# A change to a kernel

A Trainium2 kernel in raw Bass. Each change is traced through the code before it is run; then its result is given, and at the end why.

## The inputs

From the reference program:

~~~python
D_MODEL = 1024
BATCH = 1
SEQ = 256
DEPTH = 2
N_A_LAYERS = DEPTH // 2
N_B_LAYERS = DEPTH - N_A_LAYERS
A_CHUNK = 128
A_GROUPS = 8
A_WIDTH = 2 * D_MODEL
A_GROUP_DIM = A_WIDTH // A_GROUPS
B_HEADS = 16
B_HEAD_DIM = D_MODEL // B_HEADS
B_BLOCK = 256
B_TOPK = 3
B_QCHUNK = 32
N_EXPERTS = 64
TOP_K = 8
N_GROUPS = 8
TOPK_GROUPS = 4
EXPERT_DIM = 256
SHARED_DIM = 256
ROUTED_SCALE = 2.5
MOE_ROW_BLOCK = 128
RMS_EPS = 1e-6
LN_EPS = 1e-5
NEG_INF = -1e30
POOL_GROUPS = 4
POOL_GROUP_DIM = 128
POOL_WIDTH = POOL_GROUPS * POOL_GROUP_DIM
POOL_WINDOWS = (2, 4, 8, 16)
LRU_HEADS = 10
LRU_HEAD_DIM = 128
LRU_WIDTH = LRU_HEADS * LRU_HEAD_DIM
CONV_WIDTH = 4
LRU_C = 8.0
D_FF = 2816
EPS = 1e-6
IN_WIDTH = POOL_WIDTH + 2 * LRU_WIDTH + 2 * D_MODEL
_drawn_inputs = setup_inputs
def setup_inputs(seed=0):
    out = dict(first_inputs(seed))
    for name, value in second_inputs(seed + 1).items():
        if name != "x":
            out[name + "_2"] = value
    return out
def setup_inputs(seed=0):
    import zlib
    import numpy as np
    out = dict(_drawn_inputs(seed))
    spreads = {}
    factors = {'norm_mix': 8.0,
     'norm_ffn': 2.809,
     'a_b_in': 8.0,
     'a_ln_g': 8.0,
     'a_ln_b': 8.0,
     'a_b_s': 8.0,
     'kv_norm': 8.0,
     'kv_ada_b': 8.0,
     'norm_ffn1_2': 4.689,
     'norm_mix_2': 3.841,
     'pool_b_2': 54.765,
     'conv_b_2': 3.251,
     'lru_b_a_2': 48.228,
     'lru_b_x_2': 24.067,
     'norm_ffn2_2': 5.632,
     'final_norm_2': 8.777}
    for name, (base, spread) in spreads.items():
        noise = np.random.default_rng([zlib.crc32(name.encode()), seed]).standard_normal(out[name].shape)
        drawn = base * np.exp(spread * noise) if base else spread * noise
        out[name] = __import__('jax').numpy.asarray(drawn.astype(out[name].dtype))
    for name, factor in factors.items():
        out[name] = (out[name] * factor).astype(out[name].dtype)
    return out
~~~

## The kernel

This version passes the check below. Parts that the changes do not touch are left out, as marked.

~~~python
import math
from contextlib import ExitStack
import concourse.bass as bass
from concourse import mybir
F32 = mybir.dt.float32
F32R = mybir.dt.float32r
U32 = mybir.dt.uint32
I32 = mybir.dt.int32
ALU = mybir.AluOpType
ACT = mybir.ActivationFunctionType
AX = mybir.AxisListType
P = 128
D = 1024
K = D // P
S = 256
TT = S // P
W = 256
E = 64
# ... lines 19 to 24 left out
DH = 64
# ... lines 26 to 28 left out
QUARTER = 32
TOPS, MIDS, LOWS = 8, 18, 38
# ... lines 31 to 37 stand in the diff
IN_UNITS, IN_FIRST = 12, 9
LH = 10
# ... lines 40 to 43 left out
UNIT = 2048
RING = 4
SPLIT = 3
GROUPS_PER_TURN = 4
PER_TURN = 3 * GROUPS_PER_TURN
# ... lines 49 to 56 stand in the diff
RMS_EPS = 1e-6
LN_EPS = 1e-5
# ... lines 59 to 68 left out
def moe_units():
# ... lines 70 to 76 left out
    units, order = [], []
    for kind in kinds:
        unit, at = [], 0
# ... lines 80 to 91 left out
MOE, PLACE_OF = moe_units()
# ... lines 93 to 95 left out
BASE_RING = 6
OVER_WIDES = 3
GRANULES = [(blk[1], part, p) for p, unit in enumerate(MOE) for part in range(3) for blk in unit if blk[0] == "base"]
GRANULE_OF = {(e, part): g for g, (e, part, _) in enumerate(GRANULES)}
LANDS = [32 if part < 2 else 16 for _, part, _ in GRANULES]
LAYER_LANDS = [sum(LANDS[i::BASE_RING]) for i in range(BASE_RING)]
assert len(GRANULES) % BASE_RING == 0
# ... lines 103 to 110 stand in the diff
    width = min(w for _, _, _, w in MOE[p])
    return [(i, at, width) for i, (_, _, first, w) in enumerate(MOE[p]) for at in range(first, first + w, width)]
def m_order(m):
    seq = ["rank", "turnr", "index", "g0_3", "prefix", "turnw", "over", "S0"]
    for p in range(NP):
# ... lines 116 to 118 left out
        if m == 0 and p in COLUMN_PAIRS:
            late = [f"ada{COLUMN_PAIRS[p]}"]
        seq += late + fills + [f"T{p}"] + ([f"S{p + 1}"] if p + 1 < NP else [])
    return [f"moe{m}{x}" for x in seq]
class Books:
    def __init__(self):
        self.n = {}
        self.at = {}
    def book(self, what, key, count=1):
        self.at[what, key] = self.n.get(what, 0)
        self.n[what] = self.at[what, key] + count
    def own(self, bk, key, count=1):
        self.book(bk, key, count)
        self.book("own" + bk, key, count)
    def pair(self, key, count, own=True):
        book = self.own if own else self.book
# ... lines 135 to 137 left out
        for bk in "GUBM":
# ... lines 139 to 143 left out
        for bk in "MB":
            self.own(bk, "row_" + key)
    def swiglu(self, key, groups):
        self.book("unit", key, 3 * groups)
        self.book("down", key, groups)
        self.book("G", key, groups)
        self.book("U", key, groups)
        if key.startswith("ffn"):
            self.book("B", "up0_" + key)
def pair_bank(f):
    return "GU"[f % 2]
def scaled_count(n, t, by):
    before = [who for i in sorted(SCALED_BY) if i < n for who in SCALED_BY[i]]
# ... lines 157 to 162 stand in the diff
    b = Books()
    b.norm(0)
    b.own("Y", "ada_first")
    b.book("B", "gm_in1")
    b.own("B", "ws")
    b.own("M", "ws")
    b.book("unit", "gm", GM_UNITS)
    b.book("down", "gm", CHUNK_GROUPS)
    b.book("half", "gm", 3)
# ... lines 172 to 175 left out
    for m in range(2):
# ... lines 177 to 181 left out
        for f, bk in enumerate("UGB"):
# ... lines 183 to 190 left out
        b.own("B", key + "pairs", NP)
        b.book("half", key, 3)
        if m == 0:
            b.norm(2)
            b.book("half", "at", 3)
            b.book("unit", "at", 16)
# ... lines 197 to 202 stand in the diff
    for l in range(LAYERS):
        b.norm(5 + 3 * l)
        b.swiglu(f"ffn1_{l}", FF_UNITS)
        b.book("half", f"ffn1_{l}", 3)
        b.norm(6 + 3 * l)
        b.book("unit", f"mix_{l}", IN_UNITS + 8 + POOL_UNITS + LRU_UNITS + 4)
        b.book("down", f"mix_{l}", 2 + 5 + 4)
        b.pair(f"in_{l}", IN_FIRST, own=False)
        b.book("B", f"in1_{l}")
        for bk in "MB":
# ... lines 213 to 219 left out
        for bk in "GUBM":
            b.book(bk, f"gp_{l}")
            b.book(bk, f"yp_{l}")
        for bk in "GUBM":
# ... lines 224 to 227 left out
        b.book("half", f"ffn2_{l}", 3)
    return b
def swiglu_order(groups):
    order = [("gate", 0), ("up", 0)]
    for n in range(1, groups):
        order += [("gate", n), ("up", n), ("down", n - 1)]
    return order + [("down", groups - 1)]
def arrivals():
    order = [("ada", n) for n in range(ADA_FIRST)]
    for n in range(GM_UNITS):
# ... lines 238 to 243 stand in the diff
    with ExitStack() as ctx:
        place = {}
# ... lines 246 to 249 left out
        def over(name, home, at, shape, dt=F32):
            return nc.alloc_sbuf_tensor_at(name, shape, dt, offset=place[home] + 4 * at)
        def sem(name):
            return ctx.enter_context(nc.semaphore(name))
        ring = sb("ring", [P, RING, UNIT])
        part_hi = sb("part_hi", [P, SPLIT, UNIT], F32R)
        part_lo = sb("part_lo", [P, SPLIT, UNIT], F32R)
        h_hi = sb("h_hi", [P, K, S], F32R)
        h_lo = sb("h_lo", [P, K, S], F32R)
# ... lines 259 to 263 left out
        ident = sb("ident", [P, P])
# ... lines 265 to 274 left out
        before = sb("before", [P, P])
# ... lines 276 to 286 left out
        cact = sb("cact", [P, K])
        adab = sb("adab", [P, 14 * K])
        ada = sb("ada", [P, 14 * K])
# ... lines 290 to 301 left out
        stat = sb("stat", [P, 64])
        nmax = sb("nmax", [P, 2, 16])
        late_col = sb("late_col", [P, K])
        eps = sb("eps", [P, 2])
        bank = {
            "Y": ctx.enter_context(nc.psum_tensor("Y", [P, TT, D], F32)),
            "G": ctx.enter_context(nc.psum_tensor("G", [P, 2, S], F32)),
            "U": ctx.enter_context(nc.psum_tensor("U", [P, 2, S], F32)),
            "B": ctx.enter_context(nc.psum_tensor("B", [P, 2, S], F32)),
            "M": ctx.enter_context(nc.psum_tensor("M", [P, 2, S], F32)),
# ... lines 312 to 378 left out
        q_hi = over("q_hi", "arena", 10240, [P, K, S], F32R)
        q_lo = over("q_lo", "arena", 12288, [P, K, S], F32R)
# ... lines 381 to 396 left out
        wa = area(13888, LH, P)
# ... lines 398 to 403 stand in the diff
        gain_row = area(0, D)
# ... lines 405 to 408 left out
        squares = stat[:, 56:58]
        rms = stat[:, 58:60]
        half_square = stat[:, 62:64]
        def base_home(m):
            r0 = (b.at["unit", f"moe{m}"] + 3 + FIRST) % RING
            turn = [(r0 + i) % RING for i in range(RING)]
            return [("spare", 0), ("ring", turn[0]), ("ring", turn[1]), ("spare", 1), ("ring", turn[2]), ("ring", turn[3])]
        def base_granule(m, g):
            kind, a = base_home(m)[g % BASE_RING]
# ... lines 418 to 434 left out
        landed = [sem(f"landed{i}") for i in range(RING)]
# ... lines 436 to 438 left out
        ada_step = sem("ada_step")
# ... lines 440 to 445 stand in the diff
        rows_ready = sem("rows_ready")
# ... lines 447 to 459 left out
        drained = {n: sem("drained" + n) for n in "YGUBM"}
# ... lines 461 to 524 left out
        root_ready = sem("root_ready")
        dve_step = sem("dve_step")
# ... lines 527 to 533 stand in the diff
        def wait_full(eng, bk, key, i=0):
            eng.wait_ge(filled[bk], i + (b.at["own" + bk, key] + 1))
        def wait_pair_full(eng, key, f):
            wait_full(eng, pair_bank(f), key, f // 2)
        def wait_drained(eng, bk, key, i=0):
            eng.wait_ge(drained[bk], i + (b.at[bk, key] + 1))
        def wait_pair_drained(eng, key, f):
            wait_drained(eng, pair_bank(f), key, f // 2)
        def wait_free(eng, bk, key, i=0):
            n = i + b.at[bk, key]
            if not (isinstance(n, int) and n == 0):
                eng.wait_ge(drained[bk], n)
# ... lines 546 to 562 left out
        for at, name in ((2, "norm_ffn"), (5, "norm_ffn1_2"), (7, "norm_mix_2"), (9, "norm_ffn2_2")):
# ... lines 564 to 575 left out
        def cols(w, at):
            return w.rearrange("(p k) n -> p k n", k=K)[:, :, at:at + W]
        def rows_k(w, q, at):
            return w.rearrange("(p k) n -> p k n", k=K)[:, 2 * q:2 * q + 2, at:at + D]
        def rows_pc(w, n):
            return w[n * W:(n + 1) * W, :].rearrange("(p c) m -> p c m", c=2)
        def rows_cp(w, n):
            return w[n * W:(n + 1) * W, :].rearrange("(c p) m -> p c m", c=2)
        ada_units = [((A["ada_w"][v // 6] if v < 12 else A["kv_ada_w"]), q, (v % 6) * D) for v in VECTORS for q in range(4)]
        def view_a(unit):
            return unit.rearrange("p (k n) -> p k n", k=K)
        def view_b(unit):
            return unit.rearrange("p (c n) -> p c n", c=2)
        @block.sync
# ... lines 590 to 604 stand in the diff
                    eng.wait_ge(ada_step, 7 * (n // 4) + 2 * (n % 4) + 2)
            def wait_eaten(m, g):
                _, part, p = GRANULES[g]
                if part == 0:
                    eng.wait_ge(pair_half, NP * m + p + 1)
                elif part == 1:
                    eng.wait_ge(pair_up, NP * m + p + 1)
                else:
                    wait_full(eng, "B", f"moe{m}pairs", p)
            def load_ada(n):
                at = order.index(("ada", n))
                wait_slot(at)
                w, q, col = ada_units[n]
# ... lines 618 to 633 stand in the diff
                    wait_eaten(*eaten[n])
# ... lines 635 to 643 stand in the diff
                turns = (groups - 2) // GROUPS_PER_TURN
                seq = swiglu_order(groups)
                for p, n in seq[:5]:
                    load((first[p] if n == 0 else part[p][0])(n), part[p][1])
                at = state[0]
                with eng.Fori(0, turns) as i:
                    for j, (p, n) in enumerate(seq[5:5 + PER_TURN]):
                        load(part[p][0](i * GROUPS_PER_TURN + n), part[p][1], at + j, i)
# ... lines 652 to 666 left out
            for m in range(2):
# ... lines 668 to 677 left out
                def wait_place(g):
                    kind, a = home[g % BASE_RING]
                    if g >= BASE_RING:
                        wait_eaten(m, g - BASE_RING)
                    elif kind == "ring":
                        eng.wait_ge(lo_ready, unit0 + [x for x in home if x[0] == "ring"].index((kind, a)))
# ... lines 684 to 686 left out
                def load_granule(g):
                    e, part, _ = GRANULES[g]
# ... lines 689 to 695 left out
                    if part < 2:
                        ks, halves = slice(K // 2 * part, K // 2 * (part + 1)), to.rearrange("p (a k n) -> p a k n", a=2, k=K // 2)
                        for c, w in enumerate((A["moe_w_gate"], A["moe_w_up"])):
                            eng.dma_start(halves[:, c], chosen(w, e, "(p k)")[:, ks, :]).then_inc(landing, 16)
                    else:
                        eng.dma_start(view_b(to), chosen(A["moe_w_down"], e, "(p c)")).then_inc(landing, 16)
                for p in range(NP):
# ... lines 703 to 712 stand in the diff
                        if home[g % BASE_RING] == ("ring", arrival(n)[0]):
# ... lines 714 to 724 stand in the diff
                    dv = down_w.rearrange("(g p c) m -> g p c m", p=P, c=2)
                    swiglu(FF_UNITS, lambda n: gv[n], lambda n: gv[n + FF_UNITS], lambda n: dv[n])
# ... lines 727 to 730 left out
                for n in range(12):
                    load(cols(w, n * W), K)
# ... lines 733 to 747 left out
        def _(eng):
            eng.memset(ident[:], 0.0).then_inc(pool_step, 1)
# ... lines 750 to 756 left out
            for t in range(TT):
                part = mask[:, spans[t]]
# ... lines 759 to 791 left out
            for m in range(LAYERS):
                def load_over(j, to, src, landing):
                    index = bass.IndirectOffsetOnAxis(ap=over_row[:, m, j:j + 1], axis=0)
# ... lines 795 to 802 left out
                def load_over_down(j):
                    if j >= 2:
                        wait_full(eng, "B", f"moe{m}pairs", OVER_PAIR[j - 2])
# ... lines 806 to 821 left out
        def _(eng):
            rounded, squared = [0], [0]
            def next_hi(count=1, turn=0):
                for _ in range(count):
# ... lines 826 to 830 left out
                    eng.wait_ge(landed[slot], landing)
                    if n >= SPLIT:
                        eng.wait_ge(unit_done, turn * PER_TURN + (n - SPLIT + 1))
                    eng.activation(part_hi[:, n % SPLIT, :], ring[:, slot, :], ACT.Copy).then_inc(hi_ready, 1)
# ... lines 835 to 865 left out
            def gained_out(n, gain):
                i = GAINED_NORMS.index(n)
                for k in range(K):
# ... lines 869 to 872 left out
                    eng.activation(h_hi[:, k, :], turned_chunk(n, k), ACT.Identity, scale=gain[:, k:k + 1]).then_inc(out_round, 1)
# ... lines 874 to 891 left out
            def experts(m):
# ... lines 893 to 901 left out
                def y_round_out(p):
                    for half, bk in enumerate("UB"):
                        wait_full(eng, "U", f"{key}down{p}") if half == 0 else wait_full(eng, "B", key + "pairs", p)
# ... lines 905 to 910 left out
                for p in range(NP):
# ... lines 912 to 914 left out
                    if m == 0 and p - 1 in COLUMN_PAIRS:
                        wait_drained(eng, "M", f"{key}ada{COLUMN_PAIRS[p - 1]}")
                        for half in range(2):
                            rows = slice(DH * half, DH * half + DH)
# ... lines 919 to 929 left out
            def silu_group(key, n, turn=0):
                wait_done(eng, b.at["unit", key] + max(3 * n - 1, 0), turn)
                if n == 1:
                    wait_drained(eng, "B", "up0_" + key)
# ... lines 934 to 956 left out
            eng.activation(cact[:], cvec[:], ACT.Silu).then_inc(cact_ready, 1)
# ... lines 958 to 972 left out
            def group_out(g):
# ... lines 974 to 976 left out
                eng.activation(group_hi[:, g % 2], vtok[:, :, g * W:(g + 1) * W], ACT.Copy).then_inc(group_round, 1)
            for f in range(16):
                bk = "B" if f == 1 else pair_bank(f)
                wait_done(eng, b.at["unit", "gm"] + f)
                if f == 0:
                    for t, half_bk in enumerate("GU"):
                        eng.activation(vtok[:, t, 0:W], bank[half_bk][:, 0, :], ACT.Gelu_apprx_tanh).then_inc(drained[half_bk], 1)
# ... lines 984 to 994 left out
                if f == 8:
                    eng.wait_ge(var_ready, 1)
                    eng.activation(stat[:, 50:55:4], stat[:, 49:54:4], ACT.Sqrt, bias=eps[:, 1:2]).then_inc(std_ready, 1)
# ... lines 998 to 1005 left out
            for m in range(2):
# ... lines 1007 to 1015 left out
                for q, bk in enumerate("GUBM"):
                    wait_drained(eng, bk, "norm_" + NORMS[1 + 2 * m])
                    part = slice(2 * q, 2 * q + 2)
                    eng.activation(h_hi[:, part, :], h_out[:, part, :], ACT.Copy).then_inc(h_round, 1)
# ... lines 1020 to 1164 left out
        def _(eng):
            mm = eng.matmul
# ... lines 1167 to 1258 left out
            def swiglu(key, groups, ready):
                unit0 = b.at["unit", key]
                def up_first():
# ... lines 1262 to 1264 left out
                    wait_free(eng, "B", "up0_" + key)
                    up_matmuls(wait_unit(unit0 + 1), "B", True)
# ... lines 1267 to 1290 left out
            def experts(m, ready):
# ... lines 1292 to 1296 left out
                def landed(e, part):
# ... lines 1298 to 1300 left out
                def landed_wide(p, tile, half):
                    kind, n, _, _ = MOE[p][tile]
# ... lines 1303 to 1307 left out
                def landed_down(p, tile):
                    kind, n, _, _ = MOE[p][tile]
# ... lines 1310 to 1328 left out
                def ranks():
# ... lines 1330 to 1335 left out
                    for t in range(TT):
                        mm(Mf[0:E, 1, 0:1], lhsT=taken[:, t, :], rhs=ones[:, 0:1], start=(t == 0), stop=(t == 1),
                           skip_group_check=True)
                    for t in range(TT):
                        last = mm(Mf[0:E, 1, E:2 * E], lhsT=ones[:, 0:E], rhs=taken[:, t, :], start=(t == 0), stop=(t == 1),
                                  skip_group_check=True)
# ... lines 1342 to 1348 left out
                def base_tables():
                    eng.wait_ge(owner_ready, m + 1)
                    wait_drained(eng, "M", key + "turnr")
                    wait_free(eng, "M", key + "index")
# ... lines 1353 to 1368 left out
                def over_tables():
# ... lines 1370 to 1380 left out
                    mm(Mf_row[:, at:at + OVER], lhsT=expert_row[:], rhs=owner[:, E:], start=True, stop=True,
                       skip_group_check=True).then_inc(filled["M"], 1)
                def first_gather():
# ... lines 1384 to 1386 left out
                    for t in range(TT):
                        eng.wait_ge(xr_ready, TT * m + t + 1)
                        for f, bk in enumerate("UGBM"):
                            for c in range(2):
                                k = 2 * f + c
                                rhs = select[:, (1 + odd) % 2, t, :]
                                mm(bank[bk][:, c, :], lhsT=xr_hi[:, t, k, :], rhs=rhs, start=(t == 0 and c == 0), stop=False,
                                   skip_group_check=True)
                                last = mm(bank[bk][:, c, :], lhsT=xr_lo[:, t, k, :], rhs=rhs, start=False, stop=(t == 1),
                                          skip_group_check=True)
# ... lines 1397 to 1415 left out
                def up(p, ks):
# ... lines 1417 to 1420 left out
                    for k in ks:
# ... lines 1422 to 1425 left out
                        for tile, first, width in column_tiles(p):
                            at = (p % 2) * P + first
                            last = mm(bank["G"][first:first + width], lhsT=gathered[p // 2 % 2][:, k, at:at + width],
                                      rhs=units[tile][:, :, k % (K // 2), :], start=(k == 0), stop=(k == K - 1),
                                      skip_group_check=True)
# ... lines 1431 to 1440 left out
                def down(p):
                    wait_drained(eng, "M", f"{key}T{p}")
                    u = [landed_down(p, tile) for tile in range(len(MOE[p]))]
                    for half, bk in enumerate("UB"):
                        wait_free(eng, "U", f"{key}down{p}") if half == 0 else wait_free(eng, "B", pairs, p)
                        for c in range(2):
                            for tile, first, width in column_tiles(p):
                                rows = slice(first, first + width)
                                last = mm(bank[bk][rows].rearrange("p a s -> p (a s)"),
                                          lhsT=turned_hidden[:, p % 2, c, rows],
                                          rhs=u[tile][:, c, half * HALF:(half + 1) * HALF], start=(c == 0), stop=(c == 1),
                                          skip_group_check=True)
                        last.then_inc(filled[bk], 1)
                def scatter(p, t, half):
                    wait_drained(eng, "U", f"{key}down{p}") if half == 0 else wait_drained(eng, "B", pairs, p)
                    hs = slice(half * HALF, (half + 1) * HALF)
                    lhs = turned_select[:, (2 - 2 * odd + p) % 4, t * P:(t + 1) * P]
                    mm(Y[:, t, hs], lhsT=lhs, rhs=y_hi[:, hs], start=False, stop=False)
                    last = mm(Y[:, t, hs], lhsT=lhs, rhs=y_lo[:, hs], start=False, stop=(p == NP - 1))
                    if (t, half) == (1, 1):
                        last.then_inc(scattered, 1)
# ... lines 1462 to 1468 stand in the diff
                def late_columns(i):
                    wait_free(eng, "M", f"{key}ada{i}")
                    eng.wait_ge(late_step, 8 * (i + 1 - FIRST // 4))
                    for half in range(2):
                        rows = slice(DH * half, DH * half + DH)
                        last = mm(Mf[rows].rearrange("p a s -> p (a s)"), lhsT=ones[:, 0:DH],
                                  rhs=share(i)[:, half * HALF:(half + 1) * HALF], start=True, stop=True, skip_group_check=True)
# ... lines 1476 to 1534 left out
            def row_fill(key, of):
                if key == "gm":
                    eng.wait_ge(ada_ready, VECTORS.index(2) + 1)
                else:
                    eng.wait_ge(gain_ready, GAINED.index(key) + 1)
                for half, bk in enumerate("MB"):
                    wait_free(eng, bk, "row_" + key)
                    mm(bank[bk][:].rearrange("p a s -> p (a s)"), lhsT=ones[:],
                       rhs=of[:, half * HALF:(half + 1) * HALF], start=True, stop=True).then_inc(filled[bk], 1)
# ... lines 1544 to 1576 left out
            for n in range(GM_UNITS):
                if n < 16:
# ... lines 1579 to 1585 left out
                    if n == 1:
                        wait_free(eng, "B", "gm_in1")
# ... lines 1588 to 1606 left out
            for m in range(2):
# ... lines 1608 to 1613 left out
                for k in range(K // 2):
# ... lines 1615 to 1617 left out
                    for half in range(2):
                        rows = slice(half * E, (half + 1) * E)
# ... lines 1620 to 1627 left out
                def scores(pair):
                    if pair >= 2:
                        eng.wait_ge(scores_read, pair - 1)
                    for t in range(TT):
                        for head in range(2):
                            rows = slice(DH * head, DH * head + DH)
                            last = mm(raw_scores[:, 2 * (pair % 2) + head, spans[t]], lhsT=qt_[rows, pair, t * P:(t + 1) * P],
                                      rhs=kt_[rows, pair, 0:(t + 1) * P], start=True, stop=True)
                    last.then_inc(scores_ready, 1)
                def first_queries(parts):
                    u = [view_a(v) for v in parts]
                    for k in range(K):
                        eng.wait_ge(chunk_ready, K + k + 1)
                        for c in range(2):
# ... lines 1642 to 1659 stand in the diff
                            wait_drained(eng, bk, "qkv", before_f)
                        for pair in {7: (0, 1), 9: (2,), 10: (3,)}[f]:
# ... lines 1662 to 1673 left out
                def values(pair):
# ... lines 1675 to 1678 left out
                    for t in range(TT):
                        for head in range(2):
                            rows = slice(DH * head, DH * head + DH)
                            at = (2 * pair + head) * DH
                            last = mm(bank[bk][rows, 0, t * P:S], lhsT=va[:, t, at:at + DH],
                                      rhs=pt[:, pair % 2, head, 2 * t * P:(2 + t) * P], start=(t == 0), stop=(t == 1),
                                      skip_group_check=True)
# ... lines 1686 to 1698 left out
            for l in range(LAYERS):
# ... lines 1700 to 1703 left out
                for f in range(IN_UNITS):
# ... lines 1705 to 1710 left out
                    if f == 1:
                        wait_free(eng, "B", f"in1_{l}")
# ... lines 1713 to 1766 left out
        def _(eng):
            steps = [0]
            def link(ins):
                steps[0] += 1
                ins.then_inc(dve_step, 1)
                eng.wait_ge(dve_step, steps[0])
# ... lines 1773 to 1776 left out
            def add_share(n):
                at = order.index(("ada", n))
                eng.wait_ge(landed[at % RING], 16 * (at // RING + 1))
# ... lines 1780 to 1794 left out
            def next_lo(count=1, turn=0, shared=True):
                for _ in range(count):
                    n = split_off[0]
                    split_off[0] += 1
                    if n >= b.n["unit"]:
                        continue
                    slot, _ = arrival(n)
                    eng.wait_ge(hi_ready, turn * PER_TURN + (n + 1))
                    eng.tensor_tensor(part_lo[:, n % SPLIT, :], ring[:, slot, :], part_hi[:, n % SPLIT, :].bitcast(F32),
                                      ALU.subtract).then_inc(lo_ready, 1)
                    if shared and n < 2 * ADA_MORE and n % 2 == 0:
                        add_share(ADA_FIRST + n // 2)
# ... lines 1807 to 1832 left out
            def split_h(src, key, hi=h_hi, lo=h_lo):
                halves = []
                for q, bk in enumerate("GUBM"):
                    part = slice(2 * q, 2 * q + 2)
# ... lines 1837 to 1839 left out
            def lo_h(src, q, halves, hi, lo):
                part = slice(2 * q, 2 * q + 2)
# ... lines 1842 to 1854 left out
            def gained_rest(n, gain):
                for k in range(K):
                    eng.wait_ge(out_round, K * GAINED_NORMS.index(n) + k + 1)
                    eng.scalar_tensor_tensor(out=h_lo[:, k, :], in0=turned_chunk(n, k), scalar=gain[:, k:k + 1],
                                             in1=h_hi[:, k, :].bitcast(F32), op0=ALU.mult, op1=ALU.subtract)\
                       .then_inc({4: drained["B"], 5: drained["M"]}.get(k, lo_early), 1)
# ... lines 1861 to 1869 left out
            def spread_gain(gain):
                col = gain.unsqueeze(1).broadcast_to([P, P, K])
                eng.tensor_tensor(gain_diag.rearrange("p (q k) -> p q k", k=K),
                                  ident[:].unsqueeze(2).broadcast_to([P, P, K]), col, ALU.mult).then_inc(gain_ready, 1)
# ... lines 1874 to 1895 left out
            def hidden_group(key, n, turn=0):
# ... lines 1897 to 1905 left out
                if n == 0:
                    wait_drained(eng, "B", "up0_" + key)
# ... lines 1908 to 1918 left out
                for n in range(2 + turns * GROUPS_PER_TURN, groups):
                    hidden_group(key, n)
# ... lines 1921 to 1932 stand in the diff
            def experts(m):
                key, pairs = f"moe{m}", f"moe{m}pairs"
# ... lines 1935 to 1937 left out
                def choose(nb):
                    for t in range(TT):
                        for i in range(2):
                            for kind, n, first, width in MOE[2 * nb + i]:
# ... lines 1942 to 1953 left out
                def rank_experts():
# ... lines 1955 to 1962 left out
                    eng.tensor_scalar(owner[:, 0:E], slot_at[0:E, 0:E], float(GONE_RANK), place_of, ALU.add, ALU.is_equal).then_inc(owner_ready, 1)
                def turned_rank_out():
                    wait_full(eng, "M", key + "turnr")
                    eng.tensor_copy(turned_rank[:], Mf[0:E, 0, :]).then_inc(drained["M"], 1)
                def base_tables_out():
                    wait_full(eng, "M", key + "index")
# ... lines 1969 to 1972 left out
                    wait_drained(eng, "M", key + "index")
# ... lines 1974 to 1996 left out
                    eng.tensor_copy(wt[:], Mf[0:E, 0, :]).then_inc(drained["M"], 1)
# ... lines 1998 to 2027 left out
                def columns_out(i):
                    wait_full(eng, "M", f"{key}ada{i}")
                    eng.tensor_copy(late_row, Mf[:].rearrange("p a s -> p (a s)")).then_inc(drained["M"], 1)
# ... lines 2031 to 2045 left out
                eng.scalar_tensor_tensor(out=rank, in0=Mf[:, 0, 0:TT * E].rearrange("p (t e) -> p t e", t=TT),
                                         scalar=-float(GONE_RANK), in1=taken, op0=ALU.add, op1=ALU.mult).then_inc(rank_ready, 1)
# ... lines 2048 to 2065 left out
                eng.tensor_copy(blocks_to, Mf[0:E, 0, 0:1]).then_inc(drained["M"], 1)
# ... lines 2067 to 2072 left out
                for p in range(NP):
# ... lines 2074 to 2080 left out
                    if m == 0 and p - 2 in COLUMN_PAIRS:
                        late_modulation(COLUMN_PAIRS[p - 2])
# ... lines 2083 to 2085 left out
                    if m == 0 and p in COLUMN_PAIRS:
                        columns_out(COLUMN_PAIRS[p])
# ... lines 2088 to 2095 stand in the diff
                for i, (t, half) in enumerate(HALVES_OF[2 + 2 * m]):
                    if i < 3:
# ... lines 2098 to 2114 left out
            def coefficient(at, gain, scale):
                eng.scalar_tensor_tensor(out=coef[:, at, :], in0=vec(scale), scalar=1.0, in1=gains[:, gain, :],
                                         op0=ALU.add, op1=ALU.mult).then_inc(coef_ready, 1)
# ... lines 2118 to 2128 left out
            def late_modulation(i):
                eng.wait_ge(late_col_in, 32 * (i - FIRST // 4 + 1))
                vs = slice(VECTORS[i] * K, (VECTORS[i] + 1) * K)
                link(eng.tensor_tensor(ada[:, vs], late_col[:], adab[:, vs], ALU.add))
            eng.wait_ge(early_in, 16 * len(early))
            modulation("ada_first", "Y")
            coefficient(0, 0, 1)
            eng.wait_ge(coef_ready, 1)
# ... lines 2137 to 2142 stand in the diff
                if n == 0:
                    wait_drained(eng, "B", "gm_in1")
# ... lines 2145 to 2206 left out
            for m in range(2):
# ... lines 2208 to 2219 left out
                for q in range(4):
                    part = slice(2 * q, 2 * q + 2)
# ... lines 2222 to 2265 left out
                def normalise(pair):
# ... lines 2267 to 2269 left out
                    for t in range(TT):
                        part = prob[:, q, :, spans[t]]
                        o = eng.tensor_tensor(part, part, nmax[:, q, 12 + 2 * t:14 + 2 * t].unsqueeze(2)
                                              .broadcast_to([P, 2, (t + 1) * P]), ALU.mult)
# ... lines 2274 to 2282 stand in the diff
                eng.wait_ge(soft_b, 1)
                link(eng.tensor_scalar(sp[:, 2], sp[:, 1], 2.0, None, ALU.add))
# ... lines 2285 to 2288 left out
                for m in (15, 13, 11, 9, 7, 5, 3):
                    link(eng.scalar_tensor_tensor(out=sp[:, 4], in0=sp[:, 4], scalar=1.0 / m, in1=sp[:, 3],
                                                  op0=ALU.add, op1=ALU.mult))
                next_lo()
                link(eng.scalar_tensor_tensor(out=sp[:, 4], in0=sp[:, 4], scalar=1.0, in1=sp[:, 2], op0=ALU.add, op1=ALU.mult))
                link(eng.tensor_scalar(sp[:, 3], lam[:], -1.0, 0.0, ALU.mult, ALU.max))
# ... lines 2295 to 2300 stand in the diff
                maxima(1)
                next_lo()
# ... lines 2303 to 2308 stand in the diff
                maxima(3)
                for pair in range(2, PAIRS):
                    normalise(pair)
                    if pair + 2 < PAIRS:
                        maxima(pair + 2)
                for q in range(4):
                    wait_drained(eng, "B", "heads", q)
                    wait_drained(eng, "M", "heads", q)
# ... lines 2317 to 2322 stand in the diff
                next_lo()
                update("at", 3, b.at["unit", "at"] + 15)
# ... lines 2325 to 2332 left out
            for l in range(LAYERS):
# ... lines 2334 to 2350 left out
                wait_drained(eng, "B", f"in1_{l}")
# ... lines 2352 to 2488 left out
~~~

## The check

Each version is built for the chip and then run in the instruction-level simulator with its race detector on. The run must end, and the outputs must be finite and agree with the reference within bounds. A version can fail by a data race, a semaphore race, a deadlock, NaN or inf, wrong values, a read of memory that it has not written, or a refusal by the build. The simulator fills memory that was never written with NaN and refuses most reads of bytes that still belong to an earlier tile.

## Change 1, to the kernel above

~~~diff
--- before.py
+++ after.py
@@ -31,7 +31,7 @@
 OVER = 38
 TABLE = E + OVER
 GONE_RANK = 1000
-LATES = (32, 4)
+LATES = (20, 4)
 FF_UNITS = 2816 // W
 POOL_UNITS = 512 // W
 LRU_UNITS = 1280 // W
@@ -49,8 +49,10 @@
 ADA_FIRST = 8
 ADA_MORE = 12
 GM_UNITS = 24
+AT_UNIT, AT_UNITS = 27, 16
 FIRST = ADA_FIRST + ADA_MORE
-VECTORS = [0, 1, 2, 3, 4, 6, 7, 12, 13, 8, 9, 10, 5, 11]
+ADA_AT = 12
+VECTORS = [0, 1, 2, 3, 4, 6, 7, 12, 13, 5, 8, 9, 10, 11]
 FILLS = {"ada_first": (0, 2), "ada_ffn": (3, 5)}
 GAINED = ["at"]
 HALF = 512
@@ -103,8 +105,12 @@
 def granule_lands(m, g):
     return m * LAYER_LANDS[g % BASE_RING] + sum(LANDS[g % BASE_RING:g + 1:BASE_RING])
 ROW_PAIRS = (33, 34)
-LATE_FROM, LATE_FIRST = (0, 27), (FIRST, FIRST + LATES[0])
-COLUMN_PAIRS = {LATE_FROM[0] + 5 + 4 * i: FIRST // 4 + i for i in range(LATES[0] // 4 - 1)}
+AT_FIRST = FIRST + LATES[0]
+LATE_FIRST = (FIRST, AT_FIRST + ADA_AT)
+LATE_AT = ([1 + 29 * i // (LATES[0] - 1) for i in range(LATES[0])], [28 + i for i in range(LATES[1])])
+COLUMN_PAIRS = {LATE_AT[0][4 * i + 3] + 1: FIRST // 4 + i for i in range(LATES[0] // 4 - 1)}
+def late_number(n):
+    return n - FIRST - (ADA_AT if n >= AT_FIRST else 0)
 def table_column(kind, n):
     return PLACE_OF[n] if kind == "base" else E + n
 def column_tiles(p):
@@ -157,6 +163,8 @@
     return sum(by in who for who in before + list(SCALED_BY[n][:t + 1]))
 def qkv_bank(f):
     return ("Y", 0) if f == 0 else (pair_bank(f), f // 2 - (f % 2 == 0))
+def ada_place(i):
+    return [("M", 0), ("M", 1), ("B", 0)][i]
 def gate_bank(hd):
     return "UG"[hd % 2]
 def book_all():
@@ -197,6 +205,8 @@
             b.book("down", "at", 4)
             for bk, count in (("Y", 1), ("G", 5), ("U", 6)):
                 b.book(bk, "qkv", count)
+            for bk in "MB":
+                b.book(bk, "ada_at")
             for bk, count in (("G", PAIRS), ("U", PAIRS), ("B", PAIRS // 2), ("M", PAIRS // 2)):
                 b.own(bk, "heads", count)
             b.row("at")
@@ -238,6 +248,9 @@
         order += [("unit", n)]
         if n % 2 == 0:
             order += [("ada", ADA_FIRST + n // 2)]
+    order += [("unit", n) for n in range(GM_UNITS, AT_UNIT + RING)]
+    for i in range(ADA_AT):
+        order += [("ada", AT_FIRST + i), ("unit", AT_UNIT + RING + i)]
     return order
 def build(nc, A, out):
     b = book_all()
@@ -398,6 +411,9 @@
         wx = area(15168, LH, P)
         poolw = sb("poolw", [P, 4, P])
         late_row = poolw[:].rearrange("p a n -> p (a n)")
+        wide_cact = late_row[:, 0:S].rearrange("p (k n) -> p k n", k=K)
+        ada_own = late_row[:, S:2 * S].rearrange("p (i k) -> p i k", k=K)
+        own_place = stat[:, 0:QUARTER]
         mixed = area(12832, 4, S)
         otok = area(0, TT, D)
         gain_diag = area(0, D)
@@ -440,6 +456,8 @@
         late_step = sem("late_step")
         ada_ready = sem("ada_ready")
         late_col_in = sem("late_col_in")
+        wide_ready = sem("wide_ready")
+        ada_multiplied = sem("ada_multiplied")
         bias_in = sem("bias_in")
         late_in = [sem(f"late_in{i}") for i in range(2)]
         rows_round = sem("rows_round")
@@ -527,7 +545,7 @@
         block = ctx.enter_context(nc.Block())
         order = arrivals()
         def arrival(n, turn=0):
-            at = order.index(("unit", n)) if n < GM_UNITS else n + FIRST
+            at = order.index(("unit", n)) if n < AT_UNIT + AT_UNITS else n + FIRST + ADA_AT
             return at % RING, turn * (16 * PER_TURN // RING) + 16 * (at // RING + 1)
         def wait_done(eng, n, turn=0):
             eng.wait_ge(unit_done, turn * PER_TURN + (n + 1))
@@ -590,15 +608,18 @@
         def _(eng):
             state = [0]
             eaten = {}
+            queue = order + [("unit", AT_UNIT + AT_UNITS + j) for j in range(RING)]
             def load_late(n):
                 w, q, col = ada_units[n]
                 for c in range(2):
                     if n > FIRST:
-                        eng.wait_ge(late_step, 2 * (n - 1 - FIRST) + c + 1)
+                        eng.wait_ge(late_step, 2 * (late_number(n) - 1) + c + 1)
                     eng.dma_start(late_half[:, c, :], rows_k(w, q, col)[:, c, :]).then_inc(late_in[c], 16)
             def wait_read(kind, n):
                 if kind == "unit":
                     eng.wait_ge(lo_ready, n + 1)
+                elif n >= AT_FIRST:
+                    eng.wait_ge(ada_multiplied, n - AT_FIRST + 1)
                 elif n % 4 == 3:
                     eng.wait_ge(ada_ready, n // 4 + 1)
                 else:
@@ -618,16 +639,14 @@
                 eng.dma_start(view_b(ring[:, at % RING, :]), rows_k(w, q, col)).then_inc(landed[at % RING], 16)
             def wait_slot(at):
                 if at >= RING:
-                    kind, n = order[at - RING]
+                    kind, n = queue[at - RING]
                     wait_read(kind, n)
             def load(src, wide, n=None, turn=0):
                 if n is None:
                     n = state[0]
                     state[0] += 1
-                if n < GM_UNITS:
-                    wait_slot(order.index(("unit", n)))
-                elif n < GM_UNITS + RING:
-                    wait_slot_of_first(n)
+                if n < AT_UNIT + AT_UNITS + RING:
+                    wait_slot(queue.index(("unit", n)))
                 else:
                     eng.wait_ge(lo_ready, turn * PER_TURN + (n - RING + 1))
                 if n in eaten:
@@ -635,9 +654,6 @@
                 slot, _ = arrival(n)
                 dst = ring[:, slot, :]
                 eng.dma_start(view_a(dst) if wide == K else view_b(dst), src).then_inc(landed[slot], 16)
-            def wait_slot_of_first(n):
-                kind, m = (order + [("unit", GM_UNITS + j) for j in range(RING)])[n + FIRST - RING]
-                wait_read(kind, m)
             def swiglu(groups, gate, up, down, gate0=None, up0=None, down0=None):
                 part = {"gate": (gate, K), "up": (up, K), "down": (down, 2)}
                 first = {"gate": gate0 or gate, "up": up0 or up, "down": down0 or down}
@@ -703,10 +719,10 @@
                     for g in range(len(GRANULES)):
                         if GRANULES[g][2] == p:
                             load_granule(g)
-                    if LATE_FROM[m] < p <= LATE_FROM[m] + LATES[m]:
-                        load_late(LATE_FIRST[m] + p - LATE_FROM[m] - 1)
-                    if p == LATE_FROM[m] + LATES[m] + 1:
-                        eng.wait_ge(late_step, 2 * (LATE_FIRST[m] + LATES[m] - FIRST))
+                    if p in LATE_AT[m]:
+                        load_late(LATE_FIRST[m] + LATE_AT[m].index(p))
+                    if p == LATE_AT[m][-1] + 1:
+                        eng.wait_ge(late_step, 2 * late_number(LATE_FIRST[m] + LATES[m] - 1) + 2)
                         eng.dma_start(moe_bias, A["ada_b"][m, 5 * D:6 * D].partition_broadcast(P)).then_inc(bias_in, 16)
                 for g in range(len(GRANULES) - BASE_RING, len(GRANULES)):
                     for n in range(state[0], state[0] + RING):
@@ -714,11 +730,14 @@
                             eaten[n] = (m, g)
                 if m == 0:
                     assert state[0] == b.at["unit", "at"]
-                    for w in (A["b_w_q"][0], A["kv_w_k"], A["kv_w_v"]):
-                        for n in range(4):
-                            load(cols(w, n * W), K)
-                    for n in range(4):
-                        load(rows_cp(A["b_w_o"][0], n), 2)
+                    mats = (A["b_w_q"][0], A["kv_w_k"], A["kv_w_v"])
+                    for n in range(AT_UNITS):
+                        if n >= RING:
+                            load_ada(AT_FIRST + n - RING)
+                        if n < 12:
+                            load(cols(mats[n // 4], n % 4 * W), K)
+                        else:
+                            load(rows_cp(A["b_w_o"][0], n - 12), 2)
             for l in range(LAYERS):
                 def ffn(up_w, down_w):
                     gv = up_w.rearrange("(p k) (g n) -> g p k n", k=K, n=W)
@@ -1462,7 +1481,7 @@
                     if p == NP - 1 and (t, half) != (1, 1):
                         last.then_inc(half_done, 1)
                 def gain_row_half(half):
-                    eng.wait_ge(late_step, 2 * (LATE_FIRST[m] + LATES[m] - FIRST))
+                    eng.wait_ge(late_step, 2 * late_number(LATE_FIRST[m] + LATES[m] - 1) + 2)
                     wait_free(eng, "M", f"{key}row{half}")
                     part = share(VECTORS.index(5 + 6 * m))[:, half * HALF:(half + 1) * HALF]
                     mm(Mf[:].rearrange("p a s -> p (a s)"), lhsT=ones[:], rhs=part, start=True, stop=True).then_inc(filled["M"], 1)
@@ -1642,18 +1661,33 @@
                             last = exact(first_query[:, c, :], [v[:, k, c * P:(c + 1) * P] for v in u],
                                          (q_hi[:, k, :], q_lo[:, k, :]), k == 0, k == K - 1)
                     last.then_inc(unit_done, 1)
+                def multiply_ada(i):
+                    n, q = AT_FIRST + i, i % 4
+                    at = order.index(("ada", n))
+                    bk, part = ada_place(i // 4)
+                    if q == 0:
+                        wait_free(eng, bk, "ada_at")
+                    eng.wait_ge(wide_ready, 1)
+                    eng.wait_ge(landed[at % RING], 16 * (at // RING + 1))
+                    u = view_b(ring[:, at % RING, :])
+                    for c in range(2):
+                        for j in range(4):
+                            last = mm(bank[bk][QUARTER * j:QUARTER * (j + 1), part, :], lhsT=wide_cact[:, 2 * q + c, :],
+                                      rhs=u[:, c, S * j:S * (j + 1)], start=(q == 0 and c == 0), stop=(q == 3 and c == 1),
+                                      skip_group_check=True)
+                    last.then_inc(ada_multiplied, 1)
                 for f in range(12):
                     parts = wait_unit(at0 + f)
                     bk, before_f = qkv_bank(f)
                     wait_free(eng, bk, "qkv", before_f)
+                    of = (q_hi, q_lo) if f < 4 else (h_hi, h_lo)
                     if f == 0:
                         first_queries(parts)
-                        continue
-                    of = (q_hi, q_lo) if f < 4 else (h_hi, h_lo)
-                    if f < 8:
+                    elif f < 8:
                         up_matmuls(parts, bk, False, {4: 4 * 1}.get(f), of)
                     else:
                         rows_matmuls(parts, bk, h_parts=of)
+                    multiply_ada(f)
                     if f in (7, 9, 10):
                         for part in (0, 4) if f == 7 else (1, 5):
                             bk, before_f = qkv_bank(part)
@@ -1921,12 +1955,12 @@
             def add_late(n):
                 dst, q = share(n // 4), n % 4
                 for c in range(2):
-                    eng.wait_ge(late_in[c], 16 * (n - FIRST + 1))
+                    eng.wait_ge(late_in[c], 16 * (late_number(n) + 1))
                     scale = cact[:, 2 * q + c:2 * q + c + 1]
                     if q == 0 and c == 0:
                         o = eng.tensor_scalar(dst, late_half[:, c, :], scale, None, ALU.mult)
                     else:
-                        eng.wait_ge(late_step, 2 * (n - FIRST) + c)
+                        eng.wait_ge(late_step, 2 * late_number(n) + c)
                         o = eng.scalar_tensor_tensor(out=dst, in0=late_half[:, c, :], scalar=scale, in1=dst, op0=ALU.mult,
                                                      op1=ALU.add)
                     o.then_inc(late_step, 1)
@@ -2088,8 +2122,8 @@
                     if p in ROW_PAIRS:
                         row_out(ROW_PAIRS.index(p))
                     turned_hidden_out(p)
-                    if LATE_FROM[m] < p <= LATE_FROM[m] + LATES[m]:
-                        add_late(LATE_FIRST[m] + p - LATE_FROM[m] - 1)
+                    if p in LATE_AT[m]:
+                        add_late(LATE_FIRST[m] + LATE_AT[m].index(p))
                 y_rest(NP - 1)
             def update_routed(m):
                 wait_drained(eng, "M", f"moe{m}row1")
@@ -2137,6 +2171,19 @@
             chunks_rest(0, h_hi, h_lo, coef[:, 0], vec(0))
             add_share(ADA_FIRST)
             next_lo(SPLIT - 1)
+            def multiplied_modulation(i):
+                eng.wait_ge(ada_multiplied, 4 * (i + 1))
+                bk, part = ada_place(i)
+                rows = bank[bk][:, part, :].rearrange("p (i k) -> p i k", k=K)
+                o = eng.tensor_tensor(ada_own, rows, own_place.unsqueeze(2).broadcast_to([P, QUARTER, K]), ALU.mult)
+                if i == 0:
+                    link(o)
+                else:
+                    o.then_inc(drained[bk], 1)
+                    wait_drained(eng, bk, "ada_at")
+                link(eng.tensor_reduce(late_col[:], ada_own.rearrange("p i k -> p k i"), AX.X, ALU.add))
+                v = VECTORS[AT_FIRST // 4 + i]
+                link(eng.tensor_tensor(ada[:, v * K:(v + 1) * K], late_col[:], adab[:, v * K:(v + 1) * K], ALU.add))
             st = stat[:, 0:48].rearrange("p (t n s) -> p t n s", t=TT, n=4)
             def moments(n):
                 wait_pair_drained(eng, "gm_in", 2 * n)
@@ -2274,9 +2321,11 @@
                     o.then_inc(prob_ready, 1)
                 eng.wait_ge(coef_ready, 4)
                 chunks_rest(2, q_hi, q_lo, coef[:, 2], ada[:, 6 * K:7 * K])
-                next_lo(3)
+                next_lo()
+                eng.tensor_reduce(own_place, ident[:].rearrange("p (j i) -> p i j", i=QUARTER), AX.X, ALU.add)
+                eng.tensor_copy(wide_cact, cact[:].unsqueeze(2).broadcast_to([P, K, QUARTER])).then_inc(wide_ready, 1)
+                next_lo(2)
                 split_h(hkv, "norm_moe0")
-                coefficient(3, 3, 10)
                 eng.scalar_tensor_tensor(out=sp[:, 0], in0=lam[:], scalar=-1.0, in1=lam[:], op0=ALU.mult, op1=ALU.max)\
                    .then_inc(soft_a, 1)
                 next_lo(3)
@@ -2295,6 +2344,8 @@
                 link(eng.scalar_tensor_tensor(out=sp[:, 4], in0=sp[:, 4], scalar=2.0, in1=sp[:, 3], op0=ALU.mult, op1=ALU.add))
                 eng.tensor_scalar(sp[:, 0], sp[:, 4], 8.0, None, ALU.mult)
                 eng.tensor_scalar(sp[:, 1], sp[:, 4], -8.0, None, ALU.mult).then_inc(soft_c, 1)
+                eng.wait_ge(wide_ready, 1)
+                multiplied_modulation(0)
                 next_lo()
                 maxima(0)
                 next_lo()
@@ -2303,6 +2354,7 @@
                 normalise(0)
                 next_lo()
                 normalise(1)
+                multiplied_modulation(1)
                 next_lo()
                 maxima(2)
                 next_lo()
@@ -2317,6 +2369,8 @@
                     split(ot[:, 2 * q:2 * q + 2, :], b.at["down", "at"] + q, b.at["unit", "at"] + 12 + q - 2 if q >= 2 else None)
                     if q == 1:
                         next_lo()
+                        multiplied_modulation(2)
+                        coefficient(3, 3, 10)
                     if q == 2:
                         next_lo()
                         spread_gain(vec(8))
~~~

### Trace

1. The hunks in order.
   - `LATES` (32,4)→(20,4). `VECTORS` is permuted, and `AT_UNIT, AT_UNITS = 27, 16` and `ADA_AT = 12` are added.
   - `AT_FIRST`, `LATE_AT`, `COLUMN_PAIRS` and `late_number` renumber the late loads.
   - `ada_place` puts three sums in M part 0, M part 1 and B part 0.
   - `book_all` books one "ada_at" on M and one on B, before "heads".
   - `arrivals` interleaves 12 ada units with the attention units.
   - `wide_cact` and `ada_own` lie over `late_row`; `own_place` lies over `stat[:, 0:32]`. Semaphores `wide_ready` and `ada_multiplied` are new.
   - The sync engine uses `queue` for slot waits, `LATE_AT` for late loads, and `load_ada` in the attention loop.
   - PE gains `multiply_ada(f)` for f = 0..11.
   - DVE gains `multiplied_modulation(0..2)` and the two table writes; `coefficient(3, 3, 10)` moves to q == 1.

2. Vector numbering. FIRST = 20, AT_FIRST = 40, so late loads 20..39 are share indices 5..9, vectors 6, 7, 12, 13, 5. `COLUMN_PAIRS` takes indices 5..8, and index 9 is vector 5, which `gain_row_half(0)` reads. Ada units 40..51 are vectors 8, 9, 10, and `LATE_FIRST[1]` = 52 is vector 11. `late_number(52)` = 20, directly after 19. `LATE_AT[0]` runs 1 + 29i//19, from 1 to 30 with step at least 1, so the entries are distinct and `index(p)` is unique. The numbering is consistent.

3. Ring slots around unit 27. Relative positions are u27=0, u28=1, u29=2, u30=3, a0=4, u31=5, a1=6, u32=7, a2=8, u33=9, a3=10, u34=11, a4=12. Does a slot wait close a cycle? a0 waits for u27's `lo_ready`; u31 for u28; a1 for u29; a2 for `ada_multiplied` ≥ 1; a3 for u31; no, that last figure needs correcting.

4. Correction: a3 at 10 follows position 6, a1, so it waits for `ada_multiplied` ≥ 2; u33 at 9 follows u31 at 5. a4 at 12 waits for a2, value 3. The last one, a11 at 26, follows a9, value 10. Each awaited multiply comes two trips earlier than the load's own, so PE can reach it. The tail `queue` supplies units 43..46 and u43 at 28 follows u41 at 24. The ring alone does not lock.

5. Table writes. `own_place` is written by `tensor_reduce`, then `wide_cact` with `.then_inc(wide_ready, 1)`. The moments in `stat[:, 0:48]` belong to the earlier gm phase. PE waits `wide_ready` before reading, and DVE waits it before `multiplied_modulation(0)`. VectorE executes in FIFO order, so the reduce precedes the copy that signals. Shapes: 32×8 = 256 for `wide_cact`; `ada_own` is 256 columns; together they fill the 512 of `late_row`. Where `poolw` itself is loaded is left out, so nothing is concluded there.

6. Matmul legality. `lhsT` [128, 32] gives 32 output partitions at 32j, `rhs` is 256 columns, and the output is a 1 KiB half bank. A start clears the bank only on its own quadrant, by the Trainium skill's PSUM page. Each quadrant starts once per sum, so j = 0..3 do not clear one another. The operands `wide_cact` and `u` are both plain float32.

7. M shared by sums 0 and 1. `if q == 0: wait_free(eng, bk, "ada_at")` asks the same value for sums 0 and 1, and `multiplied_modulation(0)` raises no `drained`. Printed `next_lo` calls before that modulation are 3 + 3 + 1 = 7 (counting `next_lo` plus `next_lo(2)` as 3), so u31..u33 may already be split. PE may therefore pass f = 4 and run `multiply_ada(4)` into M part 1 while DVE reads M part 0. The bytes differ, but the bank and quadrants are the same. The Trainium skill's PSUM page calls an overlap of those accesses a collision. An overlap is possible, not certain.

8. M is released before its heads. `multiplied_modulation(1)` waits `ada_multiplied` ≥ 8, then increments `drained["M"]`, following `normalise(1)` and well before the q loop. Heads on M can start.

9. B: who supplies the "ada_at" drain? `b.book(bk, "ada_at")` stands before `b.own(bk, "heads", count)`. Call B's count before it N. Then `b.at["B", "ada_at"]` = N and `b.at["B", "heads"]` = N + 1. The only increment for slot N is in `multiplied_modulation(2)`, at `o.then_inc(drained[bk], 1)`.

10. Where that call stands on DVE: inside `for q in range(4)`, under `if q == 1`, after the printed `wait_drained(eng, "B", "heads", q)`. For q = 0 the wait is `drained["B"]` ≥ 0 + (N + 1) + 1 = N + 2. For q = 1 it is N + 3. Both must pass before DVE reaches the modulation.

11. Can B reach N + 2 without it? `multiply_ada(8..11)` fills B part 0 without draining it. The booked heads on B are PAIRS // 2, matching the four q trips, and `values(pair)` writes `bank[bk][rows, 0, ...]`. The entry waits of `values` are left out. With the book's ordinary `wait_free` they ask `drained["B"]` ≥ N + 1 for the first head pair, and only N exists. PE waits for DVE's modulation, no head drain follows, and DVE cannot get past q = 0. This closes a cycle on every schedule.

12. If `values` had no such wait, PE would write the first head product over B part 0 before the third sum was read, and the drain counts would be off by one. The arrangement would still be broken, but the free-before-fill protocol used for other booked banks points to the lock.

13. Remaining places. `coefficient(3, 3, 10)` after modulation 2 has its vector 10, and vector 8 would be ready before `spread_gain(vec(8))` at q == 2. In `multiplied_modulation`, the op reading PSUM has one PSUM input and one SBUF input, which is legal. Each reduction follows a completed wait on `dve_step` or `drained`.

14. Weighing: the unordered M accesses of step 7 come earlier in program order but need an overlap, or a bank-wide check, to show. The B cycle of steps 9 to 11 does not depend on timing. The forecast is a deadlock: DVE held at or before the q = 0 wait on B heads, PE held for the "ada_at" drain that DVE issues only at q = 1.

Verdict before the run: it deadlocks (chance of passing: 6 in 100).

### Result

The version failed with a data race.

~~~text
PsumBankConflict: PSUM bank conflict (core 0): DVE READ(M) and the earlier PE WRITE(M) both use PSUM bank 7, partitions 0-31, and nothing orders them: the earlier instruction is PE instruction #4115 and engine DVE is only synchronized with PE instructions through #4110.
Prior Instruction I-13162 :  PE Matmult out=[dt.float32@M_set+256:[[512, 32], [1, 256]]] in=[dt.float32@ring_set+7168:[[8192, 128], [1, 256]], dt.float32@poolw_set+32:[[512, 128], [1, 32]]] start_tensor_calc=False stop_tensor_calc=False tile_size=(128, 32) tile_position=(0, 0) 
Current Instruction I-25446 : DVE TensorTensor wait:S[ada_multiplied]>=4 out=[dt.float32@poolw_set+256:[[512, 128], [1, 256]]] in=[dt.float32@M_set:[[512, 128], [1, 256]], dt.float32@stat_set:[[64, 128], [1, 32], [0, 8]]] op=AluOpType.mult  update:S[dve_step]++1
~~~

## Trying a fix

Step 7 holds: PE #4115, multiply_ada(4), writes `M_set+256`; DVE reads `M_set` after `ada_multiplied` ≥ 4, through #4110. Repair: adjacent sums need different banks, M, B, M, and a drain per sum. Steps 9 to 11 likely hide a deadlock; the third drain must precede the heads.

~~~diff
--- before.py
+++ after.py
@@ -165,5 +165,5 @@
     return ("Y", 0) if f == 0 else (pair_bank(f), f // 2 - (f % 2 == 0))
 def ada_place(i):
-    return [("M", 0), ("M", 1), ("B", 0)][i]
+    return [("M", 0), ("B", 0), ("M", 1)][i]
 def gate_bank(hd):
     return "UG"[hd % 2]
@@ -206,6 +206,6 @@
             for bk, count in (("Y", 1), ("G", 5), ("U", 6)):
                 b.book(bk, "qkv", count)
-            for bk in "MB":
-                b.book(bk, "ada_at")
+            for bk, count in (("M", 2), ("B", 1)):
+                b.book(bk, "ada_at", count)
             for bk, count in (("G", PAIRS), ("U", PAIRS), ("B", PAIRS // 2), ("M", PAIRS // 2)):
                 b.own(bk, "heads", count)
@@ -1667,5 +1667,5 @@
                     bk, part = ada_place(i // 4)
                     if q == 0:
-                        wait_free(eng, bk, "ada_at")
+                        wait_free(eng, bk, "ada_at", part)
                     eng.wait_ge(wide_ready, 1)
                     eng.wait_ge(landed[at % RING], 16 * (at // RING + 1))
@@ -2177,9 +2177,6 @@
                 rows = bank[bk][:, part, :].rearrange("p (i k) -> p i k", k=K)
                 o = eng.tensor_tensor(ada_own, rows, own_place.unsqueeze(2).broadcast_to([P, QUARTER, K]), ALU.mult)
-                if i == 0:
-                    link(o)
-                else:
-                    o.then_inc(drained[bk], 1)
-                    wait_drained(eng, bk, "ada_at")
+                o.then_inc(drained[bk], 1)
+                wait_drained(eng, bk, "ada_at", part)
                 link(eng.tensor_reduce(late_col[:], ada_own.rearrange("p i k -> p k i"), AX.X, ALU.add))
                 v = VECTORS[AT_FIRST // 4 + i]
@@ -2360,4 +2357,5 @@
                 next_lo()
                 maxima(3)
+                multiplied_modulation(2)
                 for pair in range(2, PAIRS):
                     normalise(pair)
@@ -2370,5 +2368,4 @@
                     if q == 1:
                         next_lo()
-                        multiplied_modulation(2)
                         coefficient(3, 3, 10)
                     if q == 2:
~~~

Sum 1 now fills B while DVE reads M, and sum 2 enters M only after the first M drain. That wait adds no cycle, since the split for f = 8 already follows modulation 0 on DVE. After `maxima(3)` fourteen attention units are split, so unit 41 and then the last ada load can go out. Left-out head waits, the reload of `poolw` and the ordering of `coef_ready` remain risks, but the printed counts agree. Chance of passing: 77 in 100.

The patched version passed the check.

The run confirms that the M race is gone and that no later fault shows; the patched version was not run on a chip. The bank swap removes the reported pair: sum 1 no longer writes `M`. The try said that the sums need both different banks and a drain per sum, which is more than this pair asks. Once the banks are swapped, sum 2 already comes after the first read of `M`, because the split for f = 8 follows modulation 0 on DVE. The added drain only states that order in the counts. Neither part was run alone. Moving the third modulation was never run alone, so the "likely" deadlock, which rests on left-out head waits, stays unproven. The move also adds an order: DVE now waits for the twelfth ada multiply before `normalise(2)`.

## Why change 1 failed

The rule is that of the Trainium skill's PSUM page: guard PSUM by bank × quadrant, not by address. Before the change these lines needed no guard, because no such sums stood in `M` or `B` between the norm and the heads. A chip can be harmed: by that page an overlap raises `PSUM_COLLISION` and can corrupt the read. Whether these two overlap in time was not run.

The trace in hindsight. Step 7 had the exact pair of accesses, but step 14 ranked it below the cycle because it "need[s] an overlap, or a bank-wide check, to show". A race detector asks for an ordering, not a coincidence in time. `multiplied_modulation(0)` also stands before the q loop on DVE, so the race is met before the wait at q = 0.

Steps 9 to 11 counted the B drains correctly, but "closes a cycle on every schedule" rested on the left-out entry waits of `values`. The cycle is likely, but was not run. The patched version does not have it: B is drained after `normalise(1)` and M after `maxima(3)`, both before the q loop.

Step 4 misplaced one slot: u43 at 28 follows a10 at 24, which needs `ada_multiplied` ≥ 11, not u41. No verdict depended on it.

To carry over. When two engines access one PSUM bank on the same quadrant, at whatever addresses, check that some chain of semaphore waits orders the two accesses. Two sums in halves of one bank are such a case: the writer of the second must be ordered against the reader of the first, or the sums must lie in different banks or quadrants. Rank a missing order at its place in the two engines' streams, without asking whether the two would coincide in time.
